# Last group's second-table split moved into the first-table buffers of the expert mix; first group's split and the loader's gate-store waits repositioned

A Trainium2 kernel in raw Bass, reviewed for correctness before it was run.

## The reference

~~~python
import math
import jax, jax.numpy as jnp
from jax import lax
import numpy as np
D_MODEL = 1024
BATCH = 1
SEQ = 512
DEPTH = 2
MIX_WIDTH = D_MODEL
GM_GROUPS = 4
GM_DIM = MIX_WIDTH // 2 // GM_GROUPS
GM_W = GM_GROUPS * GM_DIM
GM_CHUNK = 128
ML_HEADS = 4
ML_DIM = MIX_WIDTH // 2 // ML_HEADS
ML_W = ML_HEADS * ML_DIM
ML_CHUNK = 128
CONV_WIDTH = 4
EV_IN = 2 * GM_W + 4 * ML_W + 2 * ML_HEADS
MLA_HEADS = 8
QK_NOPE = 128
QK_ROPE = 64
V_DIM = 128
Q_LORA = 512
KV_LORA = 256
ROPE_THETA = 10000.0
Q_BLOCK = 128
OD_IN = Q_LORA + KV_LORA + QK_ROPE
PEER_HEADS = 8
N_KEYS = 128
N_EXPERTS = N_KEYS * N_KEYS
PEER_TOPK = 16
PEER_QDIM = 256
PEER_HALF = PEER_QDIM // 2
PEER_BLOCK = 512
EPS = 1e-6
kernel_name = "hybrid_sgu_mlstm_mla_peer_trunk"
def rmsnorm(x, gain):
    xf = x.astype(jnp.float32)
    y = xf * lax.rsqrt(jnp.mean(xf * xf, axis=-1, keepdims=True) + EPS)
    return (y * gain.astype(jnp.float32)).astype(x.dtype)
def apply_rope(x, cos, sin):
    xf = x.astype(jnp.float32)
    half = QK_ROPE // 2
    x1, x2 = xf[..., :half], xf[..., half:]
    out = jnp.concatenate([x1 * cos - x2 * sin, x2 * cos + x1 * sin], axis=-1)
    return out.astype(x.dtype)
def causal_conv(z, w, b):
    S = z.shape[1]
    zp = jnp.pad(z, ((0, 0), (CONV_WIDTH - 1, 0), (0, 0)))
    out = b
    for j in range(CONV_WIDTH):
        out = out + w[j] * zp[:, j:j + S]
    return out
def chunked_spatial_gating(u, v, v_gain, ws, sb):
    B, S, _ = u.shape
    nc = S // GM_CHUNK
    vn = rmsnorm(v.reshape(B, nc, GM_CHUNK, GM_GROUPS, GM_DIM), v_gain.reshape(GM_GROUPS, GM_DIM))
    causal = jnp.tril(jnp.ones((GM_CHUNK, GM_CHUNK), dtype=bool))
    wm = jnp.where(causal[None], ws, jnp.zeros_like(ws))
    s = jnp.einsum('gts,bcsgd->bctgd', wm, vn) + sb.T[:, :, None]
    return u * s.reshape(B, S, GM_W)
def mlstm_chunkwise(q, k, v, log_i, log_f):
    B, H, S, D = q.shape
    nc = S // ML_CHUNK
    to_chunks = lambda a: jnp.moveaxis(a.reshape(B, H, nc, ML_CHUNK, *a.shape[3:]), 2, 0)
    qc, kc, vc = to_chunks(q), to_chunks(k), to_chunks(v)
    lic = to_chunks(log_i)
    bc = jnp.cumsum(to_chunks(log_f), axis=-1)
    causal = jnp.tril(jnp.ones((ML_CHUNK, ML_CHUNK), dtype=bool))
    neg_inf = jnp.float32(-jnp.inf)
    def step(carry, inp):
        C, n, m = carry
        qb, kb, vb, lib, bb = inp
        dmat = jnp.where(causal, bb[..., :, None] - bb[..., None, :] + lib[..., None, :], neg_inf)
        inter = bb + m[..., None]
        m_t = jnp.maximum(inter, jnp.max(dmat, axis=-1))
        w_intra = jnp.exp(dmat - m_t[..., None])
        w_inter = jnp.exp(inter - m_t)
        sm = jnp.einsum('bhtd,bhsd->bhts', qb, kb) * w_intra
        num = jnp.einsum('bhts,bhsd->bhtd', sm, vb) + w_inter[..., None] * jnp.einsum('bhtk,bhkv->bhtv', qb, C)
        den = jnp.sum(sm, axis=-1) + w_inter * jnp.einsum('bhtk,bhk->bht', qb, n)
        h = num / jnp.maximum(jnp.abs(den), jnp.exp(-m_t))[..., None]
        b_last = bb[..., -1]
        g = b_last[..., None] - bb + lib
        m_new = jnp.maximum(b_last + m, jnp.max(g, axis=-1))
        a = jnp.exp(b_last + m - m_new)
        w = jnp.exp(g - m_new[..., None])
        C_new = a[..., None, None] * C + jnp.einsum('bhs,bhsk,bhsv->bhkv', w, kb, vb)
        n_new = a[..., None] * n + jnp.einsum('bhs,bhsk->bhk', w, kb)
        return (C_new, n_new, m_new), h
    init = (jnp.zeros((B, H, D, D), jnp.float32), jnp.zeros((B, H, D), jnp.float32),
            jnp.zeros((B, H), jnp.float32))
    _, hs = lax.scan(step, init, (qc, kc, vc, lic, bc))
    return jnp.moveaxis(hs, 0, 2).reshape(B, H, S, D)
def sgu_mlstm_mixer(xn, w_in, gm_v_gain, gm_ws, gm_b, conv_w, conv_b, i_bias, f_bias, h_gain, w_out):
    B, S, _ = xn.shape
    proj = xn @ w_in
    o0 = 2 * GM_W
    u, vg = proj[..., :GM_W], proj[..., GM_W:o0]
    qk_pre = proj[..., o0:o0 + 2 * ML_W]
    v_m = proj[..., o0 + 2 * ML_W:o0 + 3 * ML_W]
    o_pre = proj[..., o0 + 3 * ML_W:o0 + 4 * ML_W]
    i_pre = proj[..., o0 + 4 * ML_W:o0 + 4 * ML_W + ML_HEADS]
    f_pre = proj[..., o0 + 4 * ML_W + ML_HEADS:]
    a_out = chunked_spatial_gating(jax.nn.gelu(u), jax.nn.gelu(vg), gm_v_gain, gm_ws, gm_b)
    qk = jax.nn.silu(causal_conv(qk_pre, conv_w, conv_b))
    heads = lambda t: jnp.transpose(t.reshape(B, S, ML_HEADS, ML_DIM).astype(jnp.float32), (0, 2, 1, 3))
    q = heads(qk[..., :ML_W]) * jnp.float32(ML_DIM ** -0.5)
    k = heads(qk[..., ML_W:])
    v = heads(v_m)
    log_i = jnp.transpose((i_pre + i_bias).astype(jnp.float32), (0, 2, 1))
    log_f = jnp.transpose(jax.nn.log_sigmoid((f_pre + f_bias).astype(jnp.float32)), (0, 2, 1))
    h = mlstm_chunkwise(q, k, v, log_i, log_f)
    h = rmsnorm(jnp.transpose(h, (0, 2, 1, 3)), h_gain.reshape(ML_HEADS, ML_DIM))
    b_out = jax.nn.sigmoid(o_pre) * h.reshape(B, S, ML_W).astype(xn.dtype)
    return jnp.concatenate([a_out, b_out], axis=-1) @ w_out
def mla_mixer(xn, w_in, q_gain, kv_gain, w_uq, w_ukv, w_out, cos, sin):
    B, S, _ = xn.shape
    proj = xn @ w_in
    c_q = rmsnorm(proj[..., :Q_LORA], q_gain)
    c_kv = rmsnorm(proj[..., Q_LORA:Q_LORA + KV_LORA], kv_gain)
    k_rope = apply_rope(proj[..., Q_LORA + KV_LORA:], cos, sin)
    q = (c_q @ w_uq).reshape(B, S, MLA_HEADS, QK_NOPE + QK_ROPE)
    q_nope = q[..., :QK_NOPE]
    q_rope = apply_rope(q[..., QK_NOPE:], cos[:, None, :], sin[:, None, :])
    kv = (c_kv @ w_ukv).reshape(B, S, MLA_HEADS, QK_NOPE + V_DIM)
    k_nope, v = kv[..., :QK_NOPE], kv[..., QK_NOPE:]
    nb = S // Q_BLOCK
    blocks = lambda t: jnp.moveaxis(t.reshape(B, nb, Q_BLOCK, *t.shape[2:]), 1, 0)
    scale = jnp.float32((QK_NOPE + QK_ROPE) ** -0.5)
    key_pos = jnp.arange(S)
    def attend(args):
        qn, qr, i = args
        s = jnp.einsum('bqhd,bkhd->bhqk', qn, k_nope) + jnp.einsum('bqhr,bkr->bhqk', qr, k_rope)
        q_pos = i * Q_BLOCK + jnp.arange(Q_BLOCK)
        s = jnp.where(key_pos[None, :] <= q_pos[:, None], s.astype(jnp.float32) * scale, -jnp.inf)
        p = jax.nn.softmax(s, axis=-1).astype(v.dtype)
        return jnp.einsum('bhqk,bkhd->bqhd', p, v)
    o = lax.map(attend, (blocks(q_nope), blocks(q_rope), jnp.arange(nb)))
    o = jnp.moveaxis(o, 0, 1).reshape(B, S, MLA_HEADS * V_DIM)
    return o @ w_out
def peer_ffn(xn, w_q, sub_keys, u_tab, v_tab):
    B, S, D = xn.shape
    n_tok = B * S
    blk = math.gcd(n_tok, PEER_BLOCK)
    xs = xn.reshape(n_tok // blk, blk, D)
    def retrieve(xb):
        q = (xb @ w_q).reshape(blk, PEER_HEADS, 2, PEER_HALF)
        s = jnp.einsum('thpd,hpnd->thpn', q, sub_keys).astype(jnp.float32)
        sv, si = lax.top_k(s, PEER_TOPK)
        cand_s = (sv[:, :, 0, :, None] + sv[:, :, 1, None, :]).reshape(blk, PEER_HEADS, PEER_TOPK * PEER_TOPK)
        cand_i = (si[:, :, 0, :, None] * N_KEYS + si[:, :, 1, None, :]).reshape(blk, PEER_HEADS, PEER_TOPK * PEER_TOPK)
        top_s, top_p = lax.top_k(cand_s, PEER_TOPK)
        e_idx = jnp.take_along_axis(cand_i, top_p, axis=-1)
        gate = jax.nn.softmax(top_s, axis=-1)
        ug = u_tab[e_idx]
        vg = v_tab[e_idx]
        act = jax.nn.gelu(jnp.einsum('thkd,td->thk', ug, xb).astype(jnp.float32))
        return jnp.einsum('thk,thkd->td', (gate * act).astype(xb.dtype), vg)
    return lax.map(retrieve, xs).reshape(B, S, D)
def setup_inputs(seed: int = 0) -> dict:
    key = jax.random.key(seed)
    ks = jax.random.split(key, 28)
    ne = (DEPTH + 1) // 2
    no = DEPTH // 2
    nrm = lambda k, shape, scale: jax.random.normal(k, shape, jnp.float32) * scale
    gain = lambda k, shape: 1.0 + 0.01 * jax.random.normal(k, shape, jnp.float32)
    return {
        "x": jax.random.normal(ks[0], (BATCH, SEQ, D_MODEL), jnp.float32),
        "norm_mix": gain(ks[1], (DEPTH, D_MODEL)),
        "norm_ffn": gain(ks[2], (DEPTH, D_MODEL)),
        "norm_final": gain(ks[3], (D_MODEL,)),
        "ev_w_in": nrm(ks[4], (ne, D_MODEL, EV_IN), D_MODEL ** -0.5),
        "ev_gm_v_gain": gain(ks[5], (ne, GM_W)),
        "ev_gm_ws": nrm(ks[6], (ne, GM_GROUPS, GM_CHUNK, GM_CHUNK), GM_CHUNK ** -0.5),
        "ev_gm_b": gain(ks[7], (ne, GM_GROUPS, GM_CHUNK)),
        "ev_conv_w": nrm(ks[8], (ne, CONV_WIDTH, 2 * ML_W), CONV_WIDTH ** -0.5),
        "ev_conv_b": nrm(ks[9], (ne, 2 * ML_W), 0.01),
        "ev_i_bias": nrm(ks[10], (ne, ML_HEADS), 0.01),
        "ev_f_bias": 3.0 + 0.5 * jax.random.normal(ks[11], (ne, ML_HEADS), jnp.float32),
        "ev_h_gain": gain(ks[12], (ne, ML_W)),
        "ev_w_out": nrm(ks[13], (ne, MIX_WIDTH, D_MODEL), MIX_WIDTH ** -0.5),
        "od_w_in": nrm(ks[14], (no, D_MODEL, OD_IN), D_MODEL ** -0.5),
        "od_q_gain": gain(ks[15], (no, Q_LORA)),
        "od_kv_gain": gain(ks[16], (no, KV_LORA)),
        "od_w_uq": nrm(ks[17], (no, Q_LORA, MLA_HEADS * (QK_NOPE + QK_ROPE)), Q_LORA ** -0.5),
        "od_w_ukv": nrm(ks[18], (no, KV_LORA, MLA_HEADS * (QK_NOPE + V_DIM)), KV_LORA ** -0.5),
        "od_w_out": nrm(ks[19], (no, MLA_HEADS * V_DIM, D_MODEL), (MLA_HEADS * V_DIM) ** -0.5),
        "peer_w_q": nrm(ks[20], (DEPTH, D_MODEL, PEER_HEADS * PEER_QDIM), D_MODEL ** -0.5),
        "peer_keys": nrm(ks[21], (DEPTH, PEER_HEADS, 2, N_KEYS, PEER_HALF), PEER_HALF ** -0.5),
        "peer_u": nrm(ks[22], (DEPTH, N_EXPERTS, D_MODEL), D_MODEL ** -0.5),
        "peer_v": nrm(ks[23], (DEPTH, N_EXPERTS, D_MODEL), (PEER_HEADS * PEER_TOPK) ** -0.5),
    }
def reference(x, norm_mix, norm_ffn, norm_final, ev_w_in, ev_gm_v_gain, ev_gm_ws, ev_gm_b,
              ev_conv_w, ev_conv_b, ev_i_bias, ev_f_bias, ev_h_gain, ev_w_out,
              od_w_in, od_q_gain, od_kv_gain, od_w_uq, od_w_ukv, od_w_out,
              peer_w_q, peer_keys, peer_u, peer_v):
    S = x.shape[1]
    pos = jnp.arange(S, dtype=jnp.float32)
    inv_freq = ROPE_THETA ** (-jnp.arange(QK_ROPE // 2, dtype=jnp.float32) / (QK_ROPE // 2))
    ang = pos[:, None] * inv_freq[None, :]
    cos, sin = jnp.cos(ang), jnp.sin(ang)
    for layer in range(DEPTH):
        j = layer // 2
        xn = rmsnorm(x, norm_mix[layer])
        if layer % 2 == 0:
            x = x + sgu_mlstm_mixer(xn, ev_w_in[j], ev_gm_v_gain[j], ev_gm_ws[j], ev_gm_b[j],
                                    ev_conv_w[j], ev_conv_b[j], ev_i_bias[j], ev_f_bias[j],
                                    ev_h_gain[j], ev_w_out[j])
        else:
            x = x + mla_mixer(xn, od_w_in[j], od_q_gain[j], od_kv_gain[j], od_w_uq[j],
                              od_w_ukv[j], od_w_out[j], cos, sin)
        x = x + peer_ffn(rmsnorm(x, norm_ffn[layer]), peer_w_q[layer], peer_keys[layer],
                         peer_u[layer], peer_v[layer])
    return rmsnorm(x, norm_final)
_drawn_inputs = setup_inputs
def setup_inputs(seed=0):
    import zlib
    import numpy as np
    out = dict(_drawn_inputs(seed))
    spreads = {}
    factors = {'norm_mix': 5.636,
     'norm_ffn': 64.0,
     'norm_final': 35.824,
     'ev_gm_v_gain': 27.556,
     'ev_gm_b': 21.531,
     'ev_conv_b': 64.0,
     'ev_i_bias': 64.0,
     'ev_h_gain': 64.0,
     'od_q_gain': 27.772,
     'od_kv_gain': 30.058}
    for name, (base, spread) in spreads.items():
        noise = np.random.default_rng([zlib.crc32(name.encode()), seed]).standard_normal(out[name].shape)
        drawn = base * np.exp(spread * noise) if base else spread * noise
        out[name] = __import__('jax').numpy.asarray(drawn.astype(out[name].dtype))
    for name, factor in factors.items():
        out[name] = (out[name] * factor).astype(out[name].dtype)
    return out
~~~

## The kernel before

This version passed the check below.

Parts that the change does not touch are left out, as marked.

~~~python
from contextlib import ExitStack
import concourse.bass as bass
from concourse import mybir
import numpy as np
F32 = mybir.dt.float32
F32R = mybir.dt.float32r
BF16 = mybir.dt.bfloat16
U32 = mybir.dt.uint32
I32 = mybir.dt.int32
ALU = mybir.AluOpType
ACT = mybir.ActivationFunctionType
AX = mybir.AxisListType
P = 128
D = 1024
KT = D // P
T = 512
TT = T // P
EPS = 1e-6
G_N, G_D = 4, 128
H_E, D_E = 4, 128
MIX = G_N * G_D
CONV = 4
H_A, NOPE, ROPE, V_D = 8, 128, 64, 128
Q_LORA, KV_LORA = 512, 256
A_SCALE = float(np.float32((NOPE + ROPE) ** -0.5))
H_P, KEYS, TOPK, QD = 8, 128, 16, 256
PAIRS = H_P * TOPK
NEG = -3.0e38
def runs(lo, hi):
    out = []
    for a in range(TOPK):
# ... lines 32 to 37 left out
STAIRS = runs(lambda a: 0, lambda a: TOPK // (a + 1))
EARLY = TOPK // 2
NEAR = runs(lambda a: 0, lambda a: EARLY // (a + 1))
FAR = runs(lambda a: EARLY // (a + 1), lambda a: TOPK // (a + 1))
CAND, CAND_NEAR = (sum(rows * w for _, rows, _, w in part) for part in (STAIRS, NEAR))
PICKS = ((0, EARLY, CAND_NEAR, 0), (EARLY, TOPK - EARLY, CAND, EARLY * CAND_NEAR))
PICK_WIDTH = sum(n * w for _, n, w, _ in PICKS)
GROUP = 4
N_GROUPS = KEYS // GROUP
BLOCKS = TT * 2
class Chain:
# ... lines 49 to 56 left out
    def then_pass(self, ins, passed):
        self.then(ins)
        self.eng.sem_inc(passed, 1)
def split_product(pe, out, a, b, first, last):
    pe.matmul(out, a[0], b[0], start=first, stop=False)
    pe.matmul(out, a[0], b[1], start=False, stop=False)
    return pe.matmul(out, a[1], b[0], start=False, stop=last)
def as_f32(ap):
    return ap.bitcast(F32)
class Stage:
# ... lines 67 to 73 left out
    def sb(self, name, shape, dt=F32):
        return self.ctx.enter_context(self.nc.sbuf_tensor(f"{self.name}_{name}", shape, dt))
# ... lines 76 to 78 left out
    def banks(self, n):
        return [self.ctx.enter_context(self.nc.psum_tensor(f"{self.name}_bank{i}", [P, 512], F32)) for i in range(n)]
    def sem(self, name):
        s = self.nc.alloc_semaphore(f"{self.name}_{name}")
        SEMAPHORES.append(s)
        return s
SEMAPHORES = []
def clear_semaphores(nc):
# ... lines 87 to 91 left out
    for s in SEMAPHORES:
        nc.release_semaphore(s)
# ... lines 94 to 116 left out
def norm_transpose(nc, K, name, gain, xT=None, split=None, ahead=None):
    X, ident = K["X"], K["ident"]
    HALF = TT // 2
    with Stage(nc, name) as st:
# ... lines 121 to 129 left out
        with nc.Block() as block:
# ... lines 131 to 136 left out
            def _(act):
# ... lines 138 to 143 left out
                for c in range(HALF, TT):
                    act.activation(xs[:, c], X[:, c], ACT.Copy, scale=y[:, c:c + 1]).then_inc(scaled_act, 1)
                act.wait_ge(gain_in, 16)
                for k in range(KT):
                    if not split and k % 2:
                        continue
                    act.wait_ge(turned, k + 1)
                    act.activation(split[0][:, k] if split else xT[:, k], bank[k][:], ACT.Copy, scale=gcol[:, k:k + 1]).then_inc(high, 1)
            @block.vector
            def _(dve):
# ... lines 154 to 162 left out
                for k in range(KT):
                    if split:
                        dve.wait_ge(high, k + 1)
                        dve.scalar_tensor_tensor(out=split[1][:, k], in0=bank[k][:], scalar=gcol[:, k:k + 1],
                                                 in1=split[0][:, k].bitcast(F32), op0=ALU.mult, op1=ALU.subtract)
# ... lines 168 to 178 left out
def final_norm(nc, K, gain, out):
    X = K["X"]
    with Stage(nc, "fin") as st:
# ... lines 182 to 186 left out
        with nc.Block() as block:
# ... lines 188 to 210 left out
            def _(sp):
                sp.dma_start(grow[:], gain.to_broadcast([P, D])).then_inc(gain_in, 16)
                for c in range(TT):
                    sp.wait_ge(step, 7 + c)
                    sp.dma_start(out[0, c * P:(c + 1) * P, :], xs[:, c]).then_inc(stored, 16)
                sp.wait_ge(stored, 16 * TT)
class OutputWeights:
    def __init__(self, nc, st, name, src, top):
# ... lines 219 to 231 left out
    def copy_high(self, act, k):
        act.wait_ge(self.loaded[k // (KT // 2)], 16)
        act.activation(self.split[0][:, k], self.raw[:, k], ACT.Copy).then_inc(self.copied, 1)
    def take_rest(self, pool, k):
        pool.wait_ge(self.copied, k + 1)
        high, rest = self.split
        pool.tensor_tensor(rest[:, k], self.raw[:, k], as_f32(high[:, k]), ALU.subtract)
def project_out(nc, K, name, w, cat=None, split=None):
# ... lines 240 to 242 left out
    with Stage(nc, name) as st:
# ... lines 244 to 246 left out
        with nc.Block() as block:
# ... lines 248 to 263 left out
            def _(act):
                if turn:
                    for k in range(KT):
                        act.wait_ge(turned, k + 1)
                        act.activation(ch[:, k], bank[k][:], ACT.Copy).then_inc(c_high, 1)
            @block.vector
            def _(dve):
                if turn:
                    for k in range(KT):
                        dve.wait_ge(c_high, k + 1)
                        dve.tensor_tensor(cl[:, k], bank[k][:], as_f32(ch[:, k]), ALU.subtract).then_inc(c_rest, 1)
                for b in range(BLOCKS):
                    xb = X[:, b // 2, b % 2 * 512:(b % 2 + 1) * 512]
# ... lines 277 to 281 left out
def peer_retrieve(nc, K, name, buf, ins, x, pair_i, pair_j, pair_g, limit):
    ident = K["ident"]
    M = 2 * TT
    wq, keys, w_in, k_in = buf["wq"], buf["keys"], buf["w_in"], buf["k_in"]
    with Stage(nc, name) as st:
        wq_high, wq_rest = st.sb("wq_high", [P, 2, KT, QD], F32R), buf["wq_rest"]
        qT = st.sb("qT", [P, 2, 2, T])
        S = st.sb("S", [P, 2, M, KEYS])
# ... lines 290 to 343 left out
        def take_rest(eng, u, h, first, last, done):
            ks = slice(first * KT // 2, (last + 1) * KT // 2)
            eng.wait_ge(w_high, h * 2 + (1 + last))
            eng.tensor_tensor(wq_rest[:, u, ks], wq[:, u, ks], as_f32(wq_high[:, u, ks]), ALU.subtract).then_inc(done, 1)
        with nc.Block() as block:
            @block.sync
# ... lines 350 to 435 left out
            def _(act):
                act.sem_inc(q_free, 2)
                act.sem_inc(s_free, 2)
                def query(u, h):
                    act.wait_ge(q_made, h + 1)
                    act.activation(qT[:, u, 0], bank[2 * u][:], ACT.Copy)
                    act.activation(qT[:, u, 1], bank[2 * u + 1][:], ACT.Copy).then_inc(q_out, 1)
                    act.wait_ge(q_out, h + 1)
                    act.sem_inc(q_free, 1)
                def scores(u, h):
# ... lines 446 to 448 left out
                    act.activation(S[:, u, TT:M], bank[5 + 2 * u][:].rearrange("p (c n) -> p c n", c=TT),
                                   ACT.Copy).then_inc(s_out, 1)
                    act.wait_ge(s_out, h + 1)
                    act.sem_inc(s_free, 1)
# ... lines 453 to 457 left out
                def copy_high(u, h):
                    act.wait_ge(w_in[u], h * 8 + (16 - 8 * u))
                    for half in range(2):
                        ks = slice(half * KT // 2, (half + 1) * KT // 2)
                        act.activation(wq_high[:, u, ks], wq[:, u, ks], ACT.Copy).then_inc(w_high, 1)
                def head(u, h):
                    if not isinstance(h, int) or h + 1 < H_P:
# ... lines 465 to 480 left out
                for n, dst in enumerate((pair_i, pair_j, pair_g)):
                    act.wait_ge(turned, n + 1)
                    act.activation(dst[:], bank[n][:], ACT.Copy).then_inc(spread, 1)
            @block.vector
            def _(dve):
                STEPS = 10
# ... lines 487 to 567 left out
def peer_mix(nc, K, name, u_dram, v_dram, g_dram, xh, xl, arena, pair_i, pair_j, pair_g):
    X = K["X"]
    BT = 4
    SLOTS = 4
    NB = P // BT
    ROUNDS = NB // SLOTS
    BY_DVE = BT - 1
    MARK_AHEAD = 2
    iota = K["iota"]
    KB = 1024
    with Stage(nc, name) as st:
# ... lines 579 to 581 left out
        G = [at(f"G{b}", [P, KEYS, P], 64 * b) for b in range(2)]
# ... lines 583 to 587 left out
        FRONT = 2 * GROUP * T // P
# ... lines 589 to 594 left out
        v_in = [st.sem(f"v_in{c}") for c in range(2)]
        g_in = [st.sem(f"g_in{c}") for c in range(2)]
        u_high, u_rest, v_high, v_rest = (st.sem(n) for n in ("u_high", "u_rest", "v_high", "v_rest"))
        hidden, gelued, weighed, a_high, a_rest = (st.sem(n) for n in ("hidden", "gelued", "weighed", "a_high", "a_rest"))
        made, added = st.sem("made"), st.sem("added")
        FIRST, LAST = 2, N_GROUPS - 4
        assert (LAST - FIRST) % 2 == 0
        def steps(eng, step):
            for g in range(-1, FIRST):
                step(g, g % 2)
            with eng.Fori(0, (LAST - FIRST) // 2) as i:
                for par in range(2):
                    step(i * 2 + (FIRST + par), par)
            for g in range(LAST, N_GROUPS):
                step(g, g % 2)
        def has(g, ahead):
            return not isinstance(g, int) or 0 <= g + ahead < N_GROUPS
        with nc.Block() as block:
            @block.sync
            def _(sp):
                def rows(t, g, c):
                    return t[bass.ds(g * GROUP + 2 * c, 2)].rearrange("j p n -> p j n")
                def store(c, first, end, done):
                    sp.dma_start(g_dram[first:end].rearrange("j i t -> i j t")[:, :, c * P:(c + 1) * P],
                                 G[c % 2][:, first:end]).then_inc(done, 16)
                for c in range(TT):
                    if c == TT - 1:
                        sp.wait_ge(stored[0], 32)
                        for n in range(2):
                            sp.dma_start(u_raw[:, 2 * n:2 * n + 2], rows(u_dram, 0, n)).then_inc(u_in[n], 16)
                        for n in range(2):
                            sp.dma_start(v_raw[:, 2 * n:2 * n + 2], rows(v_dram, 0, n)).then_inc(v_in[n], 16)
                    sp.wait_ge(out, SLOTS + NB * (c + 1))
                    if c < TT - 1:
                        store(c, 0, KEYS, stored[c % 2])
                def load_gates(b):
                    sp.dma_start(gate[:, b], g_dram[b * GROUP:(b + 1) * GROUP].rearrange("j p n -> p j n")).then_inc(g_in[b], 16)
                store(TT - 1, 0, FRONT, stored_front)
                for c in range(2):
                    sp.wait_ge(u_rest, 2 * c + 2)
                    sp.dma_start(u_raw[:, 2 * c:2 * c + 2], rows(u_dram, 1, c)).then_inc(u_in[c], 16)
                sp.wait_ge(stored_front, 16)
                sp.wait_ge(stored[1], 16)
                load_gates(0)
                store(TT - 1, FRONT, 2 * FRONT, stored_front)
                load_gates(1)
                store(TT - 1, 2 * FRONT, KEYS, stored[1])
                sp.wait_ge(stored_front, 32)
                sp.wait_ge(stored[1], 32)
                def step(g, par):
                    vg, ug, gg = (sp.snap(g * GROUP + k * GROUP) if not isinstance(g, int) else g * GROUP + k * GROUP for k in (1, 3, 2))
                    for c in range(2):
                        if has(g, 1) and has(g, 0):
                            src = v_dram[bass.ds(vg + 2 * c, 2)].rearrange("j p n -> p j n")
                            sp.wait_ge(v_rest, g * GROUP + (2 * c + 2))
                            sp.dma_start(v_raw[:, 2 * c:2 * c + 2], src).then_inc(v_in[c], 16)
                        if has(g, 3):
                            src = u_dram[bass.ds(ug + 2 * c, 2)].rearrange("j p n -> p j n")
                            sp.wait_ge(u_rest, g * GROUP + (2 * GROUP + 2 * c + 2))
                            sp.dma_start(u_raw[:, 2 * c:2 * c + 2], src).then_inc(u_in[c], 16)
                    if has(g, 2) and has(g, 0):
                        src = g_dram[bass.ds(gg, GROUP)].rearrange("j p n -> p j n")
                        sp.wait_ge(weighed, g * GROUP + GROUP)
                        sp.dma_start(gate[:, par], src).then_inc(g_in[par], 16)
                steps(sp, step)
            @block.gpsimd
            def _(pool):
                for c in range(TT):
                    with pool.Fori(0, ROUNDS) as i:
                        for u in range(SLOTS):
                            n0, t0 = c * NB + u, c * P + u * BT
                            pool.wait_ge(hot, i * (2 * SLOTS) + (2 * n0 + 1))
                            pool.tensor_tensor(hot_j[:, u], hot_j[:, u],
                                               pair_g[:, bass.ds(i * (SLOTS * BT) + t0, BT)].unsqueeze(2).to_broadcast([P, BT, KEYS]),
                                               ALU.mult).then_inc(gated, 1)
            @block.scalar
            def _(act):
# ... lines 672 to 680 left out
                def copy_g(c, u, n, t):
                    act.wait_ge(spread, n + (SLOTS + 1))
                    act.activation(G[c % 2][:, :, bass.ds(t, BT)].rearrange("p j t -> p t j"),
                                   bank[u][:].rearrange("p (t j) -> p t j", t=BT), ACT.Copy).then_inc(out, 1)
                for n in range(MARK_AHEAD):
                    part(n, n)
                    mark(n, n)
                for c in range(TT):
                    if c >= 2:
                        act.wait_ge(stored[c % 2], 16)
                    with act.Fori(0, ROUNDS - (c == TT - 1)) as i:
                        for u in range(SLOTS):
                            ahead = ((u + MARK_AHEAD) % SLOTS, i * SLOTS + (c * NB + u + MARK_AHEAD))
                            part(*ahead)
                            copy_g(c, u, i * SLOTS + (c * NB + u), i * (SLOTS * BT) + u * BT)
                            mark(*ahead)
                for n in range(TT * NB - SLOTS, TT * NB):
                    if n + MARK_AHEAD < TT * NB:
                        part((n + MARK_AHEAD) % SLOTS, n + MARK_AHEAD)
                        mark((n + MARK_AHEAD) % SLOTS, n + MARK_AHEAD)
                    copy_g(TT - 1, n % SLOTS, n, n * BT - (TT - 1) * P)
                def copy_u(e, s, g):
                    act.wait_ge(u_in[s // 2], g * 16 + 16)
                    if not isinstance(g, int) or g > 0:
                        act.wait_ge(hidden, e - (GROUP - 1))
                    act.activation(uh[:, s], u_raw[:, s], ACT.Copy).then_inc(u_high, 1)
                for s in range(GROUP):
                    copy_u(s, s, 0)
                def step(g, par):
                    if isinstance(g, int) and g == 0:
                        act.wait_ge(stored[1], 32)
                    for s in range(GROUP):
                        e = g * GROUP + s
                        if has(g, 0):
                            act.wait_ge(v_in[s // 2], g * 16 + 16)
                            if not isinstance(g, int) or g > 0:
                                act.wait_ge(made, g * BLOCKS)
                            act.activation(vh[:, s], v_raw[:, s], ACT.Copy).then_inc(v_high, 1)
                        if has(g, 1):
                            act.wait_ge(hidden, e + (GROUP + 1))
                            if not isinstance(g, int) or g >= 0:
                                act.wait_ge(a_rest, e + 1)
                            act.activation(act_raw[:, s], bank[4 + s][:], ACT.Gelu_apprx_tanh).then_inc(gelued, 1)
                        if has(g, 2):
                            copy_u(e + 2 * GROUP, s, g + 2)
                        if has(g, 1):
                            act.wait_ge(weighed, e + (GROUP + 1))
                            if not isinstance(g, int) or g > 0:
                                act.wait_ge(made, g * BLOCKS)
                            act.activation(ah[:, 1 - par, s], act_raw[:, s], ACT.Copy).then_inc(a_high, 1)
                steps(act, step)
            @block.vector
            def _(dve):
                for c in range(TT):
                    with dve.Fori(0, ROUNDS) as i:
                        for u in range(SLOTS):
                            n0, t0 = c * NB + u, c * P + u * BT
                            dve.wait_ge(spread, i * SLOTS + (n0 + 1))
                            for rows, pair, tokens in ((hot_j, pair_j, BT), (hot_i, pair_i, BY_DVE)):
                                shape = [P, tokens, KEYS]
                                dve.tensor_tensor(rows[:, u, 0:tokens], iota[:].unsqueeze(1).to_broadcast(shape),
                                                  pair[:, bass.ds(i * (SLOTS * BT) + t0, tokens)].unsqueeze(2).to_broadcast(shape),
                                                  ALU.is_equal).then_inc(hot, 1)
                for s in range(GROUP):
                    dve.wait_ge(u_high, s + 1)
                    dve.tensor_tensor(ul[:, s], u_raw[:, s], uh[:, s].bitcast(F32), ALU.subtract).then_inc(u_rest, 1)
                def step(g, par):
                    for s in range(GROUP):
                        e = g * GROUP + s
                        if has(g, 0):
                            dve.wait_ge(v_high, e + 1)
                            dve.tensor_tensor(vl[:, s], v_raw[:, s], vh[:, s].bitcast(F32), ALU.subtract).then_inc(v_rest, 1)
                        if has(g, 1):
                            dve.wait_ge(gelued, e + (GROUP + 1))
                            if s == 0:
                                if isinstance(g, int):
                                    dve.wait_ge(g_in[1 - par], 16 * ((g + 1) // 2 + 1))
                                else:
                                    dve.wait_ge(g_in[1 - par], (g + (2 + 1 - (1 - par))) * 8)
                            dve.tensor_tensor(act_raw[:, s], act_raw[:, s], gate[:, 1 - par, s], ALU.mult).then_inc(weighed, 1)
                        if has(g, 2):
                            dve.wait_ge(u_high, e + (2 * GROUP + 1))
                            dve.tensor_tensor(ul[:, s], u_raw[:, s], uh[:, s].bitcast(F32), ALU.subtract).then_inc(u_rest, 1)
                        if has(g, 1):
                            dve.wait_ge(a_high, e + (GROUP + 1))
                            if isinstance(g, int) and e == -GROUP:
                                dve.wait_ge(stored_front, 32)
                            dve.tensor_tensor(al[:, 1 - par, s], act_raw[:, s], ah[:, 1 - par, s].bitcast(F32),
                                              ALU.subtract).then_inc(a_rest, 1)
                    if has(g, 0):
                        for b in range(BLOCKS):
                            xb = X[:, b // 2, (b % 2) * 512:(b % 2 + 1) * 512]
                            dve.wait_ge(made, g * BLOCKS + (b + 1))
                            dve.tensor_tensor(xb, xb, bank[b % 4][:], ALU.add).then_inc(added, 1)
                steps(dve, step)
            @block.tensor
            def _(pe):
                pe.sem_inc(spread, SLOTS)
                for c in range(TT):
                    with pe.Fori(0, ROUNDS) as i:
                        for u in range(SLOTS):
                            n0 = c * NB + u
                            n = i * SLOTS + n0
                            pe.wait_ge(hot, i * (2 * SLOTS) + (2 * n0 + 2))
                            pe.wait_ge(gated, n + 1)
                            pe.wait_ge(out, n + 1)
                            for t in range(BT):
                                if t == BY_DVE:
                                    pe.wait_ge(marked, n + 1)
                                last = pe.matmul(bank[u][:, t * P:(t + 1) * P], hot_i[:, u, t], hot_j[:, u, t], start=True, stop=True)
                            last.then_inc(spread, 1)
                def step(g, par):
                    if has(g, 1):
                        for s in range(GROUP):
                            e = g * GROUP + (GROUP + s)
                            pe.wait_ge(u_rest, e + 1)
                            if not isinstance(g, int) or g >= 0:
                                pe.wait_ge(gelued, e - (GROUP - 1))
                            for k in range(KT):
                                hi, lo = uh[:, s, k * P:(k + 1) * P], ul[:, s, k * P:(k + 1) * P]
                                pe.matmul(bank[4 + s][:], hi, xh[:, k], start=(k == 0), stop=False)
                                pe.matmul(bank[4 + s][:], hi, xl[:, k], start=False, stop=False)
                                last = pe.matmul(bank[4 + s][:], lo, xh[:, k], start=False, stop=(k == KT - 1))
                            last.then_inc(hidden, 1)
                    if has(g, 0):
                        pe.wait_ge(a_rest, g * GROUP + GROUP)
                        pe.wait_ge(v_rest, g * GROUP + GROUP)
                        for b in range(BLOCKS):
                            if not isinstance(g, int) or g * BLOCKS + b >= 4:
                                pe.wait_ge(added, g * BLOCKS + (b - 3))
                            tok, col = slice(b // 2 * P, (b // 2 + 1) * P), slice(b % 2 * 512, (b % 2 + 1) * 512)
                            for s in range(GROUP):
                                hi, lo = ah[:, par, s, tok], al[:, par, s, tok]
                                pe.matmul(bank[b % 4][:], hi, vh[:, s, col], start=(s == 0), stop=False)
                                pe.matmul(bank[b % 4][:], hi, vl[:, s, col], start=False, stop=False)
                                last = pe.matmul(bank[b % 4][:], lo, vh[:, s, col], start=False, stop=(s == GROUP - 1))
                            last.then_inc(made, 1)
                steps(pe, step)
def peer(nc, K, layer, ins, g_dram):
    name = f"peer{layer}"
    with Stage(nc, name) as st:
        xh, xl = st.sb("xh", [P, KT, T], F32R), st.sb("xl", [P, KT, T], F32R)
        arena = (nc.sbuf_base + 31) // 32 * 32
        pair_i, pair_j, pair_g = (
            nc.alloc_sbuf_tensor_at(f"{name}_{n}", [P, T], F32, offset=arena + (144 + 2 * i) * 1024)
            for i, n in enumerate(("pair_i", "pair_j", "pair_g")))
        with Stage(nc, name + "x") as sx:
            for n in ("tab_i", "tab_j", "tab_g"):
                K[n] = sx.sb(n, [P, TT, PAIRS])
            wq, wq_rest = sx.sb_split("wq", [P, 2, KT, QD])
            buf = {"wq": wq, "wq_rest": wq_rest, "keys": sx.sb("keys", [P, 2, 2, KEYS]),
# ... lines 832 to 841 left out
def even_mixer(nc, K, ins):
    with Stage(nc, "ev") as st:
# ... lines 844 to 846 left out
        with Stage(nc, "evi") as si:
            B = {
# ... lines 849 to 854 left out
            with Stage(nc, "evx") as sx:
                W = {"raw": sx.sb("w_raw", [P, KT, MIX]), "in": sx.sem("w_in")}
# ... lines 857 to 868 left out
def even_project(nc, K, ins, x, W, B):
    QK = 2 * H_E
    ITEMS = QK + 1 + 4 * TT
    FQ = 32
    raw, w_in = W["raw"], W["in"]
    with Stage(nc, "evp") as st:
# ... lines 875 to 885 left out
        with nc.Block() as block:
# ... lines 887 to 926 left out
            def _(dve):
                own = Chain(dve, step)
                qk = B["qk"]
                def rest(b):
                    for k in range(KT):
                        dve.wait_ge(w_high, KT * b + k + 1)
                        dve.tensor_tensor(wl[:, b % 2, k], raw[:, k], wh[:, b % 2, k].bitcast(F32), ALU.subtract).then_inc(w_rest, 1)
                def convolve(n):
                    z = bank[n % 8]
# ... lines 936 to 946 left out
                dve.wait_ge(g_high, 1)
                dve.tensor_tensor(gl[:], wg[:], as_f32(gh[:]), ALU.subtract).then_inc(g_rest, 1)
                rest(1)
                for n in range(QK):
# ... lines 951 to 972 left out
            def _(act):
                def high(b):
                    act.wait_ge(w_in, 16 * (b + 1))
                    block_free(act, b)
                    for k in range(KT):
                        act.activation(wh[:, b % 2, k], raw[:, k], ACT.Copy).then_inc(w_high, 1)
                high(0)
                act.wait_ge(small_in, 80)
                act.activation(gh[:], wg[:], ACT.Copy).then_inc(g_high, 1)
                high(1)
                high(2)
# ... lines 984 to 1004 left out
def even_gating(nc, K, ins, B, cat, ahead):
    N = TT * G_N
# ... lines 1007 to 1069 left out
def mlstm_gates(nc, K, B, wT, col, dec, w_out):
    with Stage(nc, "evm") as st:
        ones = st.sb("ones", [H_E, P])
        b = st.sb("b", [H_E, TT, P])
        M = st.sb("M", [H_E, TT, P])
# ... lines 1075 to 1080 left out
        with nc.Block() as block:
            @block.vector
            def _(dve):
# ... lines 1084 to 1102 left out
                dve.wait_ge(turned, 1)
                dve.tensor_copy(col[:].rearrange("p k c h -> p (k c h)"), bank[4][:, 0:4 * TT * H_E]).then_inc(colled, 1)
                dve.wait_ge(colled, 1)
                dve.wait_ge(spread, 1)
# ... lines 1107 to 1146 left out
def mlstm_cells(nc, K, ins, B, wT, col, dec, cat, w_out):
    W = D_E + 1
    N = TT * H_E
    with Stage(nc, "evc") as st:
# ... lines 1151 to 1164 left out
        with nc.Block() as block:
# ... lines 1166 to 1175 left out
            def _(pe):
# ... lines 1177 to 1189 left out
                for c in range(TT):
                    tok = slice(c * P, (c + 1) * P)
                    for h in range(H_E):
# ... lines 1193 to 1198 left out
                        if n >= 2:
                            pe.wait_ge(numbered, n - 1)
                        pe.matmul(bank[4 if n % 2 else 0][:, 0:W], wT[:, h, c], v1[:, c, h], start=True, stop=True).then_inc(summed, 1)
                        if c:
                            pe.wait_ge(carried, n - H_E + 1)
                            if n >= H_E + 2:
                                pe.wait_ge(intered, n - H_E - 1)
                            pe.matmul(bank[5 if n % 2 else 1][:, 0:W], qk[:, h, tok], state[:, c, h], start=True, stop=True).then_inc(scaled, 1)
            @block.scalar
            def _(act):
                for n in range(N):
                    c, h = n // H_E, n % H_E
                    act.wait_ge(turned, c + 1)
                    act.activation(kw[:, n], bank[c % 2][:, h * P:(h + 1) * P], ACT.Copy, scale=col[:, 3, c, h:h + 1]).then_inc(keyed, 1)
                def square(n):
                    act.wait_ge(numbered, n + 1)
                    act.activation(kw[:, n], num[:, n, 0:D_E], ACT.Square, accum_out=ss[:, n:n + 1]).then_inc(summed_squares, 1)
                for n in range(H_E, N):
                    c, h = n // H_E, n % H_E
                    act.wait_ge(scaled, n - H_E + 1)
                    act.activation(inter[:, n], bank[5 if n % 2 else 1][:, 0:W], ACT.Copy, scale=col[:, 1, c, h:h + 1]).then_inc(intered, 1)
                    if n >= 2 * H_E:
                        square(n - 2 * H_E)
# ... lines 1222 to 1228 left out
            def _(dve):
# ... lines 1230 to 1233 left out
                def number(n):
                    dve.wait_ge(summed, n + 1)
                    if n >= H_E:
                        dve.wait_ge(intered, n - H_E + 1)
                        dve.tensor_tensor(num[:, n], bank[4 if n % 2 else 0][:, 0:W], inter[:, n], ALU.add).then_inc(numbered, 1)
                    else:
                        dve.tensor_copy(num[:, n], bank[4 if n % 2 else 0][:, 0:W]).then_inc(numbered, 1)
                for n in range(N):
                    c, h = n // H_E, n % H_E
# ... lines 1243 to 1270 left out
def mla_mixer(nc, K, ins):
    LAT, KB = Q_LORA + KV_LORA, 1024
    QK_, VK = Q_LORA // P, KV_LORA // P
# ... lines 1274 to 1311 left out
def rotate(dve, own, out, rows, cos, sin, tmp):
    H = ROPE // 2
# ... lines 1314 to 1318 left out
def mla_latents(nc, K, ins, x, weights, key_weights, c, cos, sin, kr, lat_in, wr_in, tab_in, limit):
    w, wl = weights
    wr, rl = key_weights
    LAT = Q_LORA + KV_LORA
    LK, HALF = LAT // P, TT // 2
    KR = 7
    with Stage(nc, "odl") as st:
# ... lines 1326 to 1336 left out
        PARTS = ((0, Q_LORA), (Q_LORA, LAT))
        WIDTHS = [(slice(p * TT, (p + 1) * TT), b - a) for p, (a, b) in enumerate(PARTS)]
        with nc.Block() as block:
# ... lines 1340 to 1371 left out
            def _(act):
                act.wait_ge(wr_in, 16)
                act.activation(rh[:], wr[:], ACT.Copy).then_inc(w_high, 1)
                for k in range(KT):
                    act.wait_ge(lat_in[k // (KT // 2)], 16)
                    act.activation(wh[:, k], w[:, k], ACT.Copy).then_inc(w_high, 1)
                for t in range(TT):
                    for part, (a, b) in enumerate(PARTS):
# ... lines 1380 to 1389 left out
                act.wait_ge(step, 2 + 6)
                scale(act, range(HALF, TT), lambda o, i, s: act.activation(o, i, ACT.Copy, scale=s)).then_inc(scaled_act, 1)
                act.wait_ge(gain_in, 16)
                for k in range(LK):
                    act.wait_ge(turned, k + 1)
                    act.activation(c[0][:, k], bank[k][:], ACT.Copy, scale=gcol[:, k:k + 1]).then_inc(c_high, 1)
            @block.vector
            def _(dve):
                own = Chain(dve, step)
                dve.wait_ge(w_high, 1)
                dve.tensor_tensor(rl[:], wr[:], as_f32(rh[:]), ALU.subtract).then_inc(w_rest, 1)
                for k in range(KT):
                    dve.wait_ge(w_high, k + 2)
                    dve.tensor_tensor(wl[:, k], w[:, k], as_f32(wh[:, k]), ALU.subtract).then_inc(w_rest, 1)
                    if k == 3:
                        dve.wait_ge(tab_in, 32)
# ... lines 1406 to 1414 left out
def mla_heads(nc, K, W, rest, heads_in, c, cos, sin, qT, qr, kT, v, limit):
    QK_, VK = Q_LORA // P, KV_LORA // P
    R = H_A * ROPE // P
    with Stage(nc, "odh") as st:
        H = {n: st.sb(f"high_{n}", [P, QK_ if n in "qr" else VK, H_A * ROPE if n == "r" else H_A * P], F32R) for n in "qrkv"}
# ... lines 1420 to 1428 left out
        with nc.Block() as block:
# ... lines 1430 to 1456 left out
            def _(act):
                act.wait_ge(heads_in, 64)
                for n, k in tiles:
                    act.activation(H[n][:, k], W[n][:, k], ACT.Copy).then_inc(w_high, 1)
                for n, (kind, i) in enumerate(order):
                    if kind == "r":
                        continue
                    act.wait_ge(made, n + 1)
                    dst = {"q": qT[:, i], "k": kT[:, i], "v": v[:, i // 2, i % 2 * 512:(i % 2 + 1) * 512]}[kind]
                    act.activation(dst, bank[n % 8][:], ACT.Copy).then_inc(by_act, 1)
            @block.vector
            def _(dve):
                own = Chain(dve, step)
                for m, (n, k) in enumerate(tiles):
                    dve.wait_ge(w_high, m + 1)
                    dve.tensor_tensor(rest[n][:, k], W[n][:, k], as_f32(H[n][:, k]), ALU.subtract).then_inc(w_rest, 1)
                for r in range(R):
                    n = H_A + r
# ... lines 1475 to 1477 left out
def mla_attend(nc, K, qT, qr, kT, kr, v, o, w_out):
    N = H_A * TT
    AHEAD = 4
    TURN = AHEAD - 1
    with Stage(nc, "oda") as st:
# ... lines 1483 to 1494 left out
        with nc.Block() as block:
# ... lines 1496 to 1507 left out
            def _(pe):
                def score(n):
# ... lines 1510 to 1514 left out
                    pe.matmul(bank[n % 3][:, 0:keys], qr[half:half + ROPE, h // 2, c * P:keys], kr[half:half + ROPE, 0:keys],
                              start=False, stop=True).then_inc(scored, 1)
                def turn(n):
                    h, c = items[n]
# ... lines 1519 to 1524 left out
                def weigh(n):
                    h, c = items[n]
                    pe.wait_ge(copied, n + 1)
                    if c == 0 and h >= 2:
                        pe.wait_ge(stored, h - 1)
                    for k in range(c + 1):
                        last = pe.matmul(bank[6 + h % 2][:, c * P:(c + 1) * P], v[:, k, h * V_D:(h + 1) * V_D],
# ... lines 1532 to 1541 left out
            def _(dve):
                dve.wait_ge(masked, 1)
                def top_of(n):
                    h, c = items[n]
                    dve.wait_ge(scored, n + 1)
                    diag = bank[n % 3][:, c * P:(c + 1) * P]
                    dve.tensor_tensor(diag, diag, mask[:], ALU.add).then_inc(hidden, 1)
                    dve.wait_ge(hidden, n + 1)
                    dve.tensor_reduce(top[:, n:n + 1], bank[n % 3][:, 0:(c + 1) * P], AX.X, ALU.max).then_inc(reduced, 1)
                    dve.wait_ge(reduced, n + 1)
# ... lines 1552 to 1559 left out
                def store_rest(h):
                    dve.wait_ge(stored_high, h + 1)
                    dve.tensor_tensor(ol[:, h], bank[6 + h % 2][:], as_f32(oh[:, h]), ALU.subtract).then_inc(stored, 1)
                for n in range(N + AHEAD + 1):
                    if n < N:
# ... lines 1565 to 1570 left out
            def _(act):
# ... lines 1572 to 1578 left out
                def copy(n):
                    h, c = items[n]
                    act.wait_ge(turned, n + 1)
                    if n >= 2:
                        act.wait_ge(summed, n - 1)
                    act.activation(pT[:, n % 2, 0:(c + 1) * P], bank[3 + n % 3][:, 0:(c + 1) * P], ACT.Copy).then_inc(copied, 1)
                def store(h):
                    act.wait_ge(summed, TT * (h + 1))
# ... lines 1587 to 1596 left out
def lay_out(a):
# ... lines 1598 to 1604 left out
    L = 2
# ... lines 1606 to 1633 left out
    LAT = Q_LORA + KV_LORA
# ... lines 1635 to 1652 left out
def program(nc, ins, out, stages="all"):
    SEMAPHORES.clear()
    with ExitStack() as ctx:
        def sb(name, shape, dt=F32):
            return ctx.enter_context(nc.sbuf_tensor(name, shape, dt))
        K = {"X": sb("X", [P, TT, D]), "ident": sb("ident", [P, P]), "iota": sb("iota", [P, KEYS]),
             "iota_i": sb("iota_i", [P, KEYS], I32), "sel": sb("sel", [H_E, H_E, P]),
             "eps": sb("eps", [P, 1]), "one": sb("one", [P, 1])}
        g_dram = nc.dram_tensor("gates", (KEYS, P, T), F32).ap()
# ... lines 1662 to 1674 left out
def kernel(**inputs):
# ... lines 1676 to 1679 left out
    ins = {n[3:]: nc.dram_tensor(n, v.shape, F32, kind="ExternalInput").ap() for n, v in arrays.items()}
    out = nc.dram_tensor("out", (1, T, D), F32, kind="ExternalOutput").ap()
# ... lines 1682 to 1684 left out
~~~

## The change

The change shortens the start and the tail of the grouped expert loop in `peer_mix`. The last group's `v` rows are split into the `uh`/`ul` buffers, which are idle once the last hidden product is done, so the split overlaps group 30's output matmuls instead of waiting for them. At the start, group 0's `v` split is hoisted ahead of the rest of step 0, and the sync engine checks the gate stores only just before the first gate load in the steps. The triple matmuls are folded into `split_product`.

~~~diff
--- before.py
+++ after.py
@@ -606,8 +606,13 @@
                 for par in range(2):
                     step(i * 2 + (FIRST + par), par)
             for g in range(LAST, N_GROUPS):
                 step(g, g % 2)
+        LAST_GROUP = N_GROUPS - 1
+        def v_place(g):
+            return (uh, ul) if isinstance(g, int) and g == LAST_GROUP else (vh, vl)
+        def splits_v(g):
+            return not isinstance(g, int) or 0 < g < LAST_GROUP
         def has(g, ahead):
             return not isinstance(g, int) or 0 <= g + ahead < N_GROUPS
         with nc.Block() as block:
             @block.sync
@@ -638,10 +643,8 @@
                 load_gates(0)
                 store(TT - 1, FRONT, 2 * FRONT, stored_front)
                 load_gates(1)
                 store(TT - 1, 2 * FRONT, KEYS, stored[1])
-                sp.wait_ge(stored_front, 32)
-                sp.wait_ge(stored[1], 32)
                 def step(g, par):
                     vg, ug, gg = (sp.snap(g * GROUP + k * GROUP) if not isinstance(g, int) else g * GROUP + k * GROUP for k in (1, 3, 2))
                     for c in range(2):
                         if has(g, 1) and has(g, 0):
@@ -651,8 +654,11 @@
                         if has(g, 3):
                             src = u_dram[bass.ds(ug + 2 * c, 2)].rearrange("j p n -> p j n")
                             sp.wait_ge(u_rest, g * GROUP + (2 * GROUP + 2 * c + 2))
                             sp.dma_start(u_raw[:, 2 * c:2 * c + 2], src).then_inc(u_in[c], 16)
+                    if isinstance(g, int) and g == 0:
+                        sp.wait_ge(stored_front, 32)
+                        sp.wait_ge(stored[1], 32)
                     if has(g, 2) and has(g, 0):
                         src = g_dram[bass.ds(gg, GROUP)].rearrange("j p n -> p j n")
                         sp.wait_ge(weighed, g * GROUP + GROUP)
                         sp.dma_start(gate[:, par], src).then_inc(g_in[par], 16)
@@ -705,18 +711,24 @@
                         act.wait_ge(hidden, e - (GROUP - 1))
                     act.activation(uh[:, s], u_raw[:, s], ACT.Copy).then_inc(u_high, 1)
                 for s in range(GROUP):
                     copy_u(s, s, 0)
+                def copy_v(s, g):
+                    act.wait_ge(v_in[s // 2], g * 16 + 16)
+                    if isinstance(g, int) and g == LAST_GROUP:
+                        act.wait_ge(hidden, N_GROUPS * GROUP)
+                    elif not isinstance(g, int) or g > 0:
+                        act.wait_ge(made, g * BLOCKS)
+                    act.activation(v_place(g)[0][:, s], v_raw[:, s], ACT.Copy).then_inc(v_high, 1)
                 def step(g, par):
                     if isinstance(g, int) and g == 0:
                         act.wait_ge(stored[1], 32)
+                        for s in range(GROUP):
+                            copy_v(s, 0)
                     for s in range(GROUP):
                         e = g * GROUP + s
-                        if has(g, 0):
-                            act.wait_ge(v_in[s // 2], g * 16 + 16)
-                            if not isinstance(g, int) or g > 0:
-                                act.wait_ge(made, g * BLOCKS)
-                            act.activation(vh[:, s], v_raw[:, s], ACT.Copy).then_inc(v_high, 1)
+                        if splits_v(g):
+                            copy_v(s, g)
                         if has(g, 1):
                             act.wait_ge(hidden, e + (GROUP + 1))
                             if not isinstance(g, int) or g >= 0:
                                 act.wait_ge(a_rest, e + 1)
@@ -727,8 +739,11 @@
                             act.wait_ge(weighed, e + (GROUP + 1))
                             if not isinstance(g, int) or g > 0:
                                 act.wait_ge(made, g * BLOCKS)
                             act.activation(ah[:, 1 - par, s], act_raw[:, s], ACT.Copy).then_inc(a_high, 1)
+                    if isinstance(g, int) and g == LAST_GROUP - 1:
+                        for s in range(GROUP):
+                            copy_v(s, LAST_GROUP)
                 steps(act, step)
             @block.vector
             def _(dve):
                 for c in range(TT):
@@ -743,14 +758,20 @@
                                                   ALU.is_equal).then_inc(hot, 1)
                 for s in range(GROUP):
                     dve.wait_ge(u_high, s + 1)
                     dve.tensor_tensor(ul[:, s], u_raw[:, s], uh[:, s].bitcast(F32), ALU.subtract).then_inc(u_rest, 1)
+                def rest_of_v(s, g):
+                    high, rest = v_place(g)
+                    dve.wait_ge(v_high, g * GROUP + (s + 1))
+                    dve.tensor_tensor(rest[:, s], v_raw[:, s], as_f32(high[:, s]), ALU.subtract).then_inc(v_rest, 1)
                 def step(g, par):
+                    if isinstance(g, int) and g == 0:
+                        for s in range(GROUP):
+                            rest_of_v(s, 0)
                     for s in range(GROUP):
                         e = g * GROUP + s
-                        if has(g, 0):
-                            dve.wait_ge(v_high, e + 1)
-                            dve.tensor_tensor(vl[:, s], v_raw[:, s], vh[:, s].bitcast(F32), ALU.subtract).then_inc(v_rest, 1)
+                        if splits_v(g):
+                            rest_of_v(s, g)
                         if has(g, 1):
                             dve.wait_ge(gelued, e + (GROUP + 1))
                             if s == 0:
                                 if isinstance(g, int):
@@ -766,8 +787,11 @@
                             if isinstance(g, int) and e == -GROUP:
                                 dve.wait_ge(stored_front, 32)
                             dve.tensor_tensor(al[:, 1 - par, s], act_raw[:, s], ah[:, 1 - par, s].bitcast(F32),
                                               ALU.subtract).then_inc(a_rest, 1)
+                    if isinstance(g, int) and g == LAST_GROUP - 1:
+                        for s in range(GROUP):
+                            rest_of_v(s, LAST_GROUP)
                     if has(g, 0):
                         for b in range(BLOCKS):
                             xb = X[:, b // 2, (b % 2) * 512:(b % 2 + 1) * 512]
                             dve.wait_ge(made, g * BLOCKS + (b + 1))
@@ -797,24 +821,21 @@
                             if not isinstance(g, int) or g >= 0:
                                 pe.wait_ge(gelued, e - (GROUP - 1))
                             for k in range(KT):
                                 hi, lo = uh[:, s, k * P:(k + 1) * P], ul[:, s, k * P:(k + 1) * P]
-                                pe.matmul(bank[4 + s][:], hi, xh[:, k], start=(k == 0), stop=False)
-                                pe.matmul(bank[4 + s][:], hi, xl[:, k], start=False, stop=False)
-                                last = pe.matmul(bank[4 + s][:], lo, xh[:, k], start=False, stop=(k == KT - 1))
+                                last = split_product(pe, bank[4 + s][:], (hi, lo), (xh[:, k], xl[:, k]), k == 0, k == KT - 1)
                             last.then_inc(hidden, 1)
                     if has(g, 0):
+                        v = v_place(g)
                         pe.wait_ge(a_rest, g * GROUP + GROUP)
                         pe.wait_ge(v_rest, g * GROUP + GROUP)
                         for b in range(BLOCKS):
                             if not isinstance(g, int) or g * BLOCKS + b >= 4:
                                 pe.wait_ge(added, g * BLOCKS + (b - 3))
                             tok, col = slice(b // 2 * P, (b // 2 + 1) * P), slice(b % 2 * 512, (b % 2 + 1) * 512)
                             for s in range(GROUP):
                                 hi, lo = ah[:, par, s, tok], al[:, par, s, tok]
-                                pe.matmul(bank[b % 4][:], hi, vh[:, s, col], start=(s == 0), stop=False)
-                                pe.matmul(bank[b % 4][:], hi, vl[:, s, col], start=False, stop=False)
-                                last = pe.matmul(bank[b % 4][:], lo, vh[:, s, col], start=False, stop=(s == GROUP - 1))
+                                last = split_product(pe, bank[b % 4][:], (hi, lo), (v[0][:, s, col], v[1][:, s, col]), s == 0, s == GROUP - 1)
                             last.then_inc(made, 1)
                 steps(pe, step)
 def peer(nc, K, layer, ins, g_dram):
     name = f"peer{layer}"
~~~

## The check

The check is the build for the chip, then a run in the instruction-level simulator with its race detector on. The run must end, and the outputs must be finite and agree with the reference within bounds. The ways it can end:

A. it passes
B. a data race: two accesses to the same memory (SBUF, PSUM or DRAM) that nothing orders, a PSUM bank conflict among them
C. a semaphore race: a wait that different increments can meet, or an increment or clear that is not ordered with a wait and can change what the wait sees
D. deadlock or hang: instructions wait on each other for ever, whether the build finds the cycle, the simulator stops, or the run times out
E. NaN or inf turns up in an output or on the way
F. wrong values: finite, but they differ from the reference by more than the check allows
G. a read of memory that was never written or still holds another tile's data, or an access out of bounds
H. the build refuses the kernel: no space, an operand or instruction that the hardware rules do not allow, or a check of the builder such as low-precision accumulation
I. the chip stops the program with an error

## The review, before the run

Constants: `N_GROUPS` = 32, `GROUP` = 4, `BLOCKS` = 8. Steps run as g = -1, 0, 1, then 13 trips giving g = 2..27, then 28..31. `LAST_GROUP` is 31, so steps 30 and 31 both have integer g and the `isinstance` tests resolve as intended. A symbolic g takes `vh`/`vl` with the old waits.

**Reuse of `uh`/`ul` for group 31 (riskiest).**
- The earlier readers are PE's hidden matmuls of group 31 and DVE's `ul` subtraction.
- ACT writes `uh` after `act.wait_ge(hidden, N_GROUPS * GROUP)`, which is 128. PE makes exactly 32*4 increments, the last four in the first half of its step 30.
- PE waited for `u_rest` up to 128 before those matmuls, so DVE's reads of `uh` and writes of `ul` are also behind that wait.
- DVE writes `ul` only after `v_high` reaches 125+s, which ACT raises after the same wait. The WAR on `ul` is therefore closed transitively.
- No `copy_u` follows, since `has(30, 2)` is false and group 31's `u` copy belongs to step 29.
- PE step 31 reads through `v_place(31)` after `v_rest` >= 128.
- Group 30's products still read `vh`/`vl`, which group 31 no longer touches, so dropping the `made` wait there is right.

**Counts.**
- `v_high` and `v_rest` gain four per group, once each: group 0 in the hoisted loop, 1..30 through `splits_v`, 31 at the end of step 30. Step -1 and step 31 add none. The total is 128 and group order is kept.
- `v_in[c]` reaches 32*16 = 512, matching `g * 16 + 16` for g = 31. SP issues that load in step 30 after `v_rest` >= 122 or 124, which DVE's step-30 loop supplies.

**Deadlock in step 30.**
- DVE now runs `rest_of_v(s, 31)` before its eight adds. That needs hidden = 128 and group 31's load.
- PE produces hidden = 128 before its step-30 output blocks. Those matmuls need `added` only up to 236 from step 29 and `gelued` up to 124, also from step 29.
- PE block 4 waits for `added` >= 241, which comes after DVE's new work, but nothing in that work waits on PE's output blocks of step 30. There is no cycle.
- ACT's `ah` copy waits for `made` >= 240, which is PE's step 29.

**Step 0.**
- ACT's four `copy_v` calls need only `stored[1]` >= 32 and `v_in` >= 16. DVE's four rests need only `v_high`.
- SP issues the last store before any step, so the wait can be met.
- `vl` stays ordered behind the G1 store through `v_high`.

**Moved SP waits.**
- What now passes ahead of them is the `u` loads for groups 2 and 3 and the `v` load for group 1.
- The arena offsets are not shown. However, `u_raw` and `v_raw` are already loaded for group 0 while chunk 3 is being written to `G[1]`, so they cannot overlap it. Each reload still waits for `u_rest` or `v_rest`.
- `uh`/`ul` are likewise written for group 0 before the G1 stores are awaited.
- The first gate load in the steps, keys 8..11, still comes after both waits, so DRAM reads of `g_dram` are ordered. `load_gates(0)` and `load_gates(1)` read keys 0..7, inside `FRONT` = 32.
- `al` keeps DVE's own `stored_front` wait and `vh` keeps ACT's `stored[1]` wait.

**Semaphore races.** Each compute counter still has one engine incrementing it at this stage. Every later DMA increment on `u_in`, `v_in` or `stored` follows consumption or completion of the earlier one.

**PSUM.** Bank use and the `added`/`made` handshake are unchanged. `split_product` issues hi*hi, hi*lo, lo*hi in the same order, with start on the first and stop on the last.

**Shapes and dtypes.** `uh[:, s]` takes a 1024-wide row for `u`, as `vh[:, s]` does for `v`. Both pairs already serve as matmul operands in the same split scheme, and `as_f32` is the same bitcast. No space is added.

**Numerics.** The values and summation order are the same.

The place deserving least trust is the `uh`/`ul` handover together with the unseen arena offsets. The visible waits close both.

Chances: A 93%, B 3%, C 1%, D 1%, E 0.3%, F 0.7%, G 0.3%, H 0.5%, I 0.2%.

Forecast: A.

## The result

The version passed the check.

## Which parts matter

Each of these was run through the same check:

- the change without its part at lines 642 to 655 (from `sp.wait_ge(stored_front, 32)`) of the kernel before: passed the check
- the change without its part at lines 801 to 816 (from `pe.matmul(bank[4 + s][:], hi, xh[:, k], start=(k == 0), stop=False)`) of the kernel before: gave wrong values ("output 0 (1, 512, 1024): relative error 1.098e-01 (under 2e-2 is asked for); farthest at (0, 133, 549): -57.806983947753906 for 12.987773895263672")

## Why

**Last group's rows in `uh`/`ul`.** With `N_GROUPS` = 32 and `GROUP` = 4, the last hidden products are those for group 31. PE makes them in the first half of its step 30, and they bring `hidden` to 128. ACT overwrites `uh` only after `act.wait_ge(hidden, N_GROUPS * GROUP)`.

PE took `pe.wait_ge(u_rest, e + 1)` up to 128 before those products, so DVE's own reads of `uh` and writes of `ul` are behind that wait too. DVE then writes `ul` only after `v_high` passes 124, which ACT raises after the same wait. No later `copy_u` touches the pair, because `has(30, 2)` is false. In this place the wait repeats an earlier one: ACT's gelu part of step 30 has already run `act.wait_ge(hidden, e + (GROUP + 1))` up to 128, so either wait holds the overwrite back until PE has finished reading `uh`.

**All three engines must agree on the place.** ACT and DVE write through `v_place(g)`, and PE must read through it. The run that left out the part at lines 801 to 816 decides this. PE went back to `vh`/`vl`, which in step 31 still hold group 30's rows, because `v_place(31)` sent group 31's rows to `uh`/`ul`. Group 31's activations were then multiplied by the wrong rows, and the check reported finite wrong values, "relative error 1.098e-01 (under 2e-2 is asked for)". The counts on `v_rest` still matched, and neither a hang nor a race was the failure reported. The same part also folds the triple matmuls into `split_product`. That helper issues the same three products in the same order with the same flags, so the fold does not account for the error.

**Order in step 30.** In code order, DVE's four `rest_of_v(s, LAST_GROUP)` stand before its eight adds of step 30. PE's output blocks 0 to 3 of that step wait for `added` 237 to 240, all given by step 29. Block 4 waits for 241, the first add of step 30.

DVE's new work needs `v_high` up to 128. ACT gives that after `hidden` 128 and the load of group 31. PE reaches `hidden` 128 before any output block of the step, so nothing waits in a circle.

Had `copy_v` kept the general wait `made >= g * BLOCKS` for group 31, ACT would have waited at the end of step 30 for 248. PE could reach only 244 before block 4, and DVE's add 241 stands after the rests that need ACT. That would hang (not run). The separate branch, which leaves that wait out, is what allows the early placement.

**Counts.** Group 0 is split in the hoisted loops, groups 1 to 30 through `splits_v`, and group 31 at the end of step 30. Each group adds four to `v_high` and to `v_rest`, once and in order, for a total of 128. SP issues group 31's `v` load after `v_rest` reaches 122 and 124, which DVE's step-30 loop supplies before it asks for group 31.

**Moved SP waits.** The waits on `stored_front` and `stored[1]` now stand in step 0, still before the first gate load in the steps (group 2, keys 8 to 11). The loads that pass ahead of them are guarded by `u_rest` or `v_rest`. The version without this part also passed, so both positions pass the check and the move is not needed for that.

**Not settled.** No run isolates the hoist of group 0, the `hidden` threshold, or the placement of the rests before the adds. The arena offsets are left out; that the early loads miss `G[1]` is supported by the pass, not by a printed line. No timing is shown.

## On a chip

The pass does not show that the start or the tail is shorter on a chip, and no chip run is shown. The handovers do not lean on program order alone: the new reads follow a semaphore raised by the producing instruction, PE's read of `uh` by way of DVE's wait on `v_high`. A semaphore is a remedy that "VectorE: DVE Perf Modes" in the Trainium skill gives even for a read-after-write within one engine. The DMA waits that the change touches are for full multiples of 16, which the skill's "DMA: Bandwidth & Descriptors" gives as the sign that all data has landed, provided that no two DMAs in flight share the semaphore; here each earlier DMA on these semaphores is awaited before the next is issued.

## The review in hindsight

The forecast was right. Two steps decided it. The first was following `hidden` = 128 back through PE's `u_rest` wait, which closed both the read of `uh` and the write of `ul`. The second was walking step 30 with numbers: `added` 236 and 241 against DVE's new place for the rests. The review also noted that PE reads through `v_place(31)`, and the run without the PE part shows that this reading side carries the result.

One sentence claims slightly too much: "The visible waits close both" covers the arena offsets as well. Those were closed by an inference, namely that `u_raw`, `v_raw`, `uh` and `ul` were already in use while `G[1]` was live in a version that passed, rather than by a wait. The inference was sound, and the review had spelled it out earlier.

## What to carry to other kernels

When one iteration's data moves to another buffer, check every writer and every reader for that iteration. With the reader left on the old buffer, the semaphore counts here still matched and the result was finite but wrong. Find the last reader of the borrowed buffer and confirm that the new write waits for that reader's final count, in numbers, through its own wait, an earlier one on the same engine, or transitively through another engine's wait, as DVE's write of `ul` does here through `v_high`. A wait that is moved later should still stand before the first access that needs it; here both positions passed.
